# A change to a kernel

A Trainium2 kernel in Tile. Each change is traced through the code before it is run; then its result is given, and at the end why.

## The inputs

From the reference program:

~~~python
D_MODEL = 1024
BATCH = 1
SEQ = 256
DEPTH = 2
EPS = 1e-6
NEG_BIG = -1e30
CONV_A_WIDTH = D_MODEL
CONV_A_K = 3
ATTN_HEADS = 16
HEAD_DIM = 64
ATTN_WIDTH = ATTN_HEADS * HEAD_DIM
ROT_DIM = HEAD_DIM // 4
ROPE_THETA = 500000.0
DILATED_PATTERNS = ((128, 1), (512, 4), (2048, 16))
Q_BLOCK = 128
SSD_EXPAND = 2
SSD_WIDTH = SSD_EXPAND * D_MODEL
SSD_HEAD_DIM = 64
SSD_HEADS = SSD_WIDTH // SSD_HEAD_DIM
SSD_GROUPS = 4
SSD_STATE = 128
SSD_CONV_K = 5
SSD_CHUNK = 128
SSD_CONV_DIM = SSD_WIDTH + 2 * SSD_GROUPS * SSD_STATE
N_BRANCH = 3
D_FF = 4 * D_MODEL
IN_SIZES = (3 * CONV_A_WIDTH, 3 * ATTN_WIDTH, SSD_WIDTH, SSD_CONV_DIM, 2 * SSD_HEADS, N_BRANCH * D_MODEL)
D_IN_PROJ = 3 * CONV_A_WIDTH + 3 * ATTN_WIDTH + SSD_WIDTH + SSD_CONV_DIM + 2 * SSD_HEADS + N_BRANCH * D_MODEL
kernel_name = "hybrid_conv_dilattn_ssd_encoder"
_drawn_inputs = setup_inputs
def setup_inputs(seed: int = 0) -> dict:
    key = jax.random.key(seed)
    ks = jax.random.split(key, 20)
    f32 = jnp.float32
    nrm = lambda k, shape, scale: jax.random.normal(k, shape, f32) * scale
    x = jax.random.normal(ks[0], (BATCH, SEQ, D_MODEL), f32)
    offsets = jax.random.randint(ks[1], (BATCH, 1), 0, 1024, dtype=jnp.int32)
    positions = offsets + jnp.arange(SEQ, dtype=jnp.int32)[None, :]
    dt_init = jnp.exp(jax.random.uniform(ks[9], (DEPTH, 2, SSD_HEADS), f32, math.log(1e-3), math.log(1e-1)))
    return {
        "x": x,
        "positions": positions,
        "mix_norm_w": 1.0 + nrm(ks[2], (DEPTH, D_MODEL), 0.02),
        "w_in": nrm(ks[3], (DEPTH, D_MODEL, D_IN_PROJ), D_MODEL ** -0.5),
        "conv_a_w": nrm(ks[4], (DEPTH, CONV_A_K, CONV_A_WIDTH), CONV_A_K ** -0.5),
        "w_a_out": nrm(ks[5], (DEPTH, CONV_A_WIDTH, D_MODEL), CONV_A_WIDTH ** -0.5),
        "w_b_out": nrm(ks[6], (DEPTH, ATTN_WIDTH, D_MODEL), ATTN_WIDTH ** -0.5),
        "ssd_conv_w": nrm(ks[7], (DEPTH, SSD_CONV_K, SSD_CONV_DIM), SSD_CONV_K ** -0.5),
        "ssd_conv_b": nrm(ks[8], (DEPTH, SSD_CONV_DIM), 0.02),
        "ssd_a_log": jnp.log(jax.random.uniform(ks[10], (DEPTH, 2, SSD_HEADS), f32, 1.0, 16.0)),
        "ssd_dt_bias": dt_init + jnp.log(-jnp.expm1(-dt_init)),
        "ssd_d": 1.0 + nrm(ks[11], (DEPTH, SSD_HEADS), 0.02),
        "ssd_norm_w": 1.0 + nrm(ks[12], (DEPTH, SSD_WIDTH), 0.02),
        "w_c_out": nrm(ks[13], (DEPTH, SSD_WIDTH, D_MODEL), SSD_WIDTH ** -0.5),
        "w_o": nrm(ks[14], (DEPTH, D_MODEL, D_MODEL), D_MODEL ** -0.5),
        "mlp_norm_w": 1.0 + nrm(ks[15], (DEPTH, D_MODEL), 0.02),
        "w_ff1": nrm(ks[16], (DEPTH, D_MODEL, D_FF), D_MODEL ** -0.5),
        "w_ff2": nrm(ks[17], (DEPTH, D_FF, D_MODEL), D_FF ** -0.5),
        "final_norm_w": 1.0 + nrm(ks[18], (D_MODEL,), 0.02),
    }
def setup_inputs(seed=0):
    import zlib
    import numpy as np
    out = dict(_drawn_inputs(seed))
    spreads = {}
    factors = {'ssd_conv_b': 3.032, 'ssd_d': 8.0, 'ssd_norm_w': 4.662, 'final_norm_w': 2.91}
    for name, (base, spread) in spreads.items():
        noise = np.random.default_rng([zlib.crc32(name.encode()), seed]).standard_normal(out[name].shape)
        drawn = base * np.exp(spread * noise) if base else spread * noise
        out[name] = __import__('jax').numpy.asarray(drawn.astype(out[name].dtype))
    for name, factor in factors.items():
        out[name] = (out[name] * factor).astype(out[name].dtype)
    return out
~~~

## The kernel

This version passes the check below.

~~~python
import heapq
import math
from contextlib import ExitStack
import numpy as np
import concourse.bass as bass
import concourse.tile as tile
from concourse import mybir
from concourse._compat import with_exitstack
F32 = mybir.dt.float32
F32R = mybir.dt.float32r
I32 = mybir.dt.int32
AF = mybir.ActivationFunctionType
ALU = mybir.AluOpType
PSUM = bass.MemoryType.PSUM
P = 128
D = 1024
S = 256
DEPTH = 2
KT = 8
HEADS = 16
FF = 4 * D
EPS = 1e-6
C_MIXW, C_MLPW, C_CONVA, C_SCW, C_SCB, C_SNW, C_SD, C_DTB, C_ALOG, C_SGN = (
    0, 8, 16, 40, 160, 184, 200, 216, 217, 218)
NSMALL = 219
K_ID, K_CNT, K_TRI, K_MSK, K_INVF, K_ROT, K_ROTC, K_RSGN = (
    0, 128, 640, 1152, 1408, 1409, 1410, 1411)
NCONST = 1412
SWAP = [j + 8 if j < 8 else j - 8 if j < 16 else j for j in range(32)]
TWO_PI = 2.0 * math.pi
PRIO_W = 300
T2 = 4
ATT_DELAY = 5
SSD_EVERY = 3
CUM_BUFS = 4
Y_DELAY = 6
SSD_RESUME = 5
SSD_START = 4
GN_DELAY = 9, 9
GN_DELAY2 = 6, 5
def _bits(v, n):
    m, e = math.frexp(v)
    return math.ldexp(round(m * 2.0**n), e - n)
PI_1 = _bits(TWO_PI, 11)
PI_2 = _bits(TWO_PI - PI_1, 11)
PI_3 = TWO_PI - PI_1 - PI_2
class Slots:
    def __init__(self):
        self.now, self.seq, self.heap = 0, 0, []
    def launch(self, job, delay=0):
        heapq.heappush(self.heap, (self.now + delay, self.seq, job))
        self.seq += 1
    def tick(self):
        self.now += 1
        while self.heap and self.heap[0][0] <= self.now:
            _, seq, job = heapq.heappop(self.heap)
            d = next(job, None)
            if d is not None:
                heapq.heappush(self.heap, (self.now + max(d, 1), seq, job))
    def until(self, done):
        while not done():
            assert self.heap
            self.tick()
@with_exitstack
def trunk_kernel(ctx: ExitStack, tc: tile.TileContext, xT, pos, wst, wdt, small, fin, consts, out):
    nc = tc.nc
    PE, ACT, DVE, POOL = nc.tensor, nc.scalar, nc.vector, nc.gpsimd
    cpool = ctx.enter_context(tc.tile_pool(name="cpool", bufs=1))
    b8 = ctx.enter_context(tc.tile_pool(name="b8", bufs=11))
    wraw = ctx.enter_context(tc.tile_pool(name="wraw", bufs=4))
    wspl = ctx.enter_context(tc.tile_pool(name="wspl", bufs=3))
    tmp = ctx.enter_context(tc.tile_pool(name="tmp", bufs=1))
    dram = ctx.enter_context(tc.tile_pool(name="dram", bufs=1, space=bass.MemoryType.DRAM))
    psp = ctx.enter_context(tc.tile_pool(name="psp", bufs=1, space=PSUM))
    ctx.enter_context(tc.manual_schedule(engines={mybir.EngineType.PE}))
    x = cpool.tile([P, KT, S], F32, name="x")
    cst = cpool.tile([P, NCONST], F32, name="cst")
    sm = [cpool.tile([P, NSMALL], F32, name=f"sm{l}") for l in range(DEPTH)]
    posi = tmp.tile([P, S], I32, name="posi", tag="rt3")
    FIRST = 10**6
    with tc.high_priority(offset=FIRST):
        nc.scalar.dma_start(sm[0], small[0])
    for c2, rank in enumerate((0, 2, 4, 5)):
        with tc.high_priority(offset=FIRST - 10000 * rank):
            nc.sync.dma_start(x[:, 2 * c2 : 2 * c2 + 2, :], xT[:, 2 * c2 : 2 * c2 + 2, :])
    with tc.high_priority(offset=FIRST - 60000):
        nc.sync.dma_start(cst, consts)
    nc.gpsimd.dma_start(posi, pos.to_broadcast([P, S]))
    nc.gpsimd.dma_start(sm[1], small[1])
    ident = cst[:, K_ID : K_ID + 128]
    cntm = cst[:, K_CNT : K_CNT + 512].rearrange("p (q k) -> p q k", q=2)
    tri = cst[:, K_TRI : K_TRI + 512].rearrange("p (j l) -> p j l", j=4)
    ones = cpool.tile([P, 2], F32, name="ones")
    POOL.memset(ones, 1.0)
    epsc = cpool.tile([P, 1], F32, name="epsc")
    POOL.memset(epsc, EPS)
    msk = cst[:, K_MSK : K_MSK + 256].rearrange("p (d l) -> p d l", d=2)
    cosT = cpool.tile([P, S], F32, name="cosT")
    sinT = cpool.tile([P, S], F32, name="sinT")
    def bank(tag, bufs):
        return psp.tile([P, 512], F32, name=tag, tag=tag, bufs=bufs)
    def mmbank():
        return bank("mm", 4)
    def big(name, dt=F32R):
        return b8.tile([P, 8, 256], dt, name=name, tag="b8")
    def t2k(name):
        return tmp.tile([P, 2, 256], F32, name=name, tag="t2", bufs=T2)
    def halves(ps):
        return ps.rearrange("p (h s) -> p h s", h=2)
    slots = Slots()
    tick = slots.tick
    class Stream:
        def __init__(self, l):
            self.l, self.i = l, 0
        def load(self, src):
            rank = {(0, 1): 1, (0, 2): 3}.get((self.l, self.i))
            with tc.high_priority(offset=FIRST - 10000 * rank if rank else PRIO_W):
                raw = wraw.tile([P, 1024], F32, name="raw")
                nc.sync.dma_start(raw, src)
            with tc.high_priority(offset=PRIO_W):
                wh = wspl.tile([P, 1024], F32R, name="wh")
                wl = wspl.tile([P, 1024], F32R, name="wl")
                n = 512 if rank else 1024
                for i in range(0, 1024, n):
                    split_to(wh[:, i : i + n], wl[:, i : i + n], raw[:, i : i + n])
            return wh, wl
        def next(self):
            p, h = divmod(self.i, 2)
            self.i += 1
            return self.load(wst[self.l, p][:, h * 1024 : h * 1024 + 1024])
    def split_to(dst_h, dst_l, src):
        ACT.copy(dst_h, src)
        DVE.tensor_tensor(dst_l, src, dst_h.bitcast(F32), ALU.subtract)
    def product(ps, w, r, kts=range(8), first=True, last=True):
        wh, wl = (t.rearrange("p (k c) -> p k c", k=8) for t in w)
        rh, rl = r
        for kt in kts:
            PE.matmul(ps, wh[:, kt, :], rh[:, kt, :], start=first and kt == kts[0], stop=False,
                      skip_group_check=True)
            PE.matmul(ps, wh[:, kt, :], rl[:, kt, :], start=False, stop=False, skip_group_check=True)
            PE.matmul(ps, wl[:, kt, :], rh[:, kt, :], start=False, stop=last and kt == kts[-1],
                      skip_group_check=True)
            if kt % 4 == 3:
                tick()
    def chunks(st, n, r, kbs=None):
        ps = mmbank()
        for h in range(n):
            if kbs is None:
                product(ps[:, h * 256 : h * 256 + 256], st.next(), r)
            else:
                for kb in range(kbs):
                    product(ps[:, h * 256 : h * 256 + 256], st.next(), r[kb], range(8), kb == 0, kb == kbs - 1)
        return halves(ps)[:, 0:n, :]
    class Pairs:
        def __init__(self, name, n):
            self.t = [big(f"{name}{i}").rearrange("p (k q) s -> p k q s", q=2) for i in range(n)]
        def both(self, kt):
            return self.t[kt // 4][:, kt % 4].rearrange("p q s -> p (q s)")
        def part(self, kt, q, n=1):
            return self.t[kt // 4][:, kt % 4 : kt % 4 + n, q, :]
        def parts(self):
            return [(t[:, :, 0, :], t[:, :, 1, :]) for t in self.t]
    def crossed(st, r, kbs=1):
        ps = mmbank()
        for kb in range(kbs):
            wh, wl = (t.rearrange("p (k c) -> p k c", k=8) for t in st.next())
            for k in range(8):
                kt = 8 * kb + k
                PE.matmul(ps, wh[:, k, :], r.both(kt), start=kt == 0, stop=False, skip_group_check=True)
                PE.matmul(ps[:, 0:256], wl[:, k, :], r.part(kt, 0)[:, 0, :], start=False,
                          stop=kt == 8 * kbs - 1, skip_group_check=True)
                if k % 4 == 3:
                    tick()
        return ps
    def wide(st, r, sink, lag=0):
        rows = sum(h.shape[1] for h, _ in r)
        per = r[0][0].shape[1]
        for c in range(2):
            ps = [mmbank(), mmbank()]
            n = rows // 2
            ws = {}
            order = [(i, t) for i in range(n) for t in range(2)]
            for i, t in sorted(order, key=lambda a: (a[0] + lag * a[1], a[1])):
                if t == 0:
                    ws[i] = [t_.rearrange("p (k c) -> p k c", k=2) for t_ in st.next()]
                wh, wl = ws[i] if t == 0 else ws.pop(i)
                us = slice(t * 128, t * 128 + 128)
                for k in range(2):
                    kt = 2 * i + k
                    rh, rl = (t_[:, kt % per, us] for t_ in r[kt // per])
                    PE.matmul(ps[t], rh, wh[:, k, :], start=kt == 0, stop=False)
                    PE.matmul(ps[t], rh, wl[:, k, :], start=False, stop=False)
                    PE.matmul(ps[t], rl, wh[:, k, :], start=False, stop=kt == rows - 1)
                if i == n - 1:
                    sink(t, c, ps[t])
                tick()
    def half(tile_, t, c):
        v_ = tile_.rearrange("p a b -> p (a b)").rearrange("p (t c) -> p t c", t=2)
        return v_[:, t, c * 512 : c * 512 + 512]
    GROUPS = [(0, 2), (2, 2), (4, 2), (6, 1), (7, 1)]
    class Squares:
        def __init__(self):
            self.acc = tmp.tile([P, 2, 256], F32, name="sqa", bufs=2)
            self.n = 0
        def add(self, c):
            n = c.shape[1]
            if self.n == 0:
                assert n == 2
                ACT.activation(self.acc, c, AF.Square)
            else:
                sq = t2k("sq")
                ACT.activation(sq[:, 0:n, :], c, AF.Square)
                a = self.acc[:, 0:n, :]
                DVE.tensor_tensor(a, a, sq[:, 0:n, :], ALU.add)
            self.n += n
        def mean(self, n, sqrt):
            a = self.acc[:, 0, :]
            DVE.tensor_tensor(a, a, self.acc[:, 1, :], ALU.add)
            ps = bank("pt", 1)
            for t in range(2):
                PE.matmul(ps[:, t : t + 1], a[:, t * 128 : t * 128 + 128], ones[:, 0:1],
                          start=True, stop=True)
            ms = tmp.tile([P, 2], F32, name="ms", bufs=2)
            rs = tmp.tile([P, 2], F32, name="rs", bufs=2)
            if sqrt:
                ACT.activation(ms, ps[:, 0:2], AF.Sqrt, bias=epsc, scale=1.0 / n)
            else:
                DVE.tensor_scalar(ms, ps[:, 0:2], 1.0 / n, EPS, ALU.mult, ALU.add)
            DVE.reciprocal(rs, ms)
            return rs
    def bcast_tokens(rs):
        ps = bank("pt", 1)
        for t in range(2):
            PE.matmul(ps[:, t * 128 : t * 128 + 128], rs[:, t : t + 1].to_broadcast([P, P]), ident,
                      start=True, stop=True)
        return ps[:, 0:256]
    def scaled_split(dst, kt, wcol):
        h, lo = (dst.part(kt, q)[:, 0, :] for q in range(2)) if isinstance(dst, Pairs) else (
            t[:, kt, :] for t in dst)
        ACT.activation(h, x[:, kt, :], AF.Copy, scale=wcol)
        DVE.scalar_tensor_tensor(lo, x[:, kt, :], wcol, h.bitcast(F32), ALU.mult, ALU.subtract)
    def rotary_tables():
        pf = tmp.tile([P, S], F32, name="pf", tag="rt0")
        DVE.tensor_copy(pf, posi)
        ang = tmp.tile([P, S], F32, name="ang", tag="rt1")
        DVE.tensor_scalar(ang, pf, cst[:, K_INVF : K_INVF + 1], None, ALU.mult)
        MAG = 1.5 * 2.0**23
        k = tmp.tile([P, S], F32, name="rk", tag="rt2")
        DVE.tensor_scalar(k, ang, 1.0 / TWO_PI, MAG, ALU.mult, ALU.add)
        DVE.tensor_scalar(k, k, MAG, None, ALU.subtract)
        kh = tmp.tile([P, S], F32, name="rkh", tag="rt3")
        MAG2 = MAG * 4096.0
        DVE.tensor_scalar(kh, k, MAG2, None, ALU.add)
        DVE.tensor_scalar(kh, kh, MAG2, None, ALU.subtract)
        kl = tmp.tile([P, S], F32, name="rkl", tag="rt0")
        DVE.tensor_tensor(kl, k, kh, ALU.subtract)
        for kk, c in ((kh, PI_1), (kl, PI_1), (kh, PI_2), (kl, PI_2), (k, PI_3)):
            DVE.scalar_tensor_tensor(ang, kk, -c, ang, ALU.mult, ALU.add)
        lim = 3.1415925
        DVE.tensor_scalar(ang, ang, lim, -lim, ALU.min, ALU.max)
        sn = tmp.tile([P, S], F32, name="sn", tag="rt2")
        ACT.activation(sn, ang, AF.Sin)
        DVE.tensor_scalar(sinT, sn, cst[:, K_RSGN : K_RSGN + 1], None, ALU.mult)
        DVE.scalar_tensor_tensor(ang, ang, -1.0, ang, ALU.mult, ALU.max)
        DVE.tensor_scalar(ang, ang, -1.0, math.pi / 2, ALU.mult, ALU.add)
        cs = tmp.tile([P, S], F32, name="cs", tag="rt3")
        ACT.activation(cs, ang, AF.Sin)
        DVE.tensor_scalar(cosT, cs, cst[:, K_ROT : K_ROT + 1], cst[:, K_ROTC : K_ROTC + 1], ALU.mult, ALU.add)
    def final(st, r, r2):
        xt = big("xtok", F32).rearrange("p a b -> p (a b)").rearrange("p (t c) -> p t c", t=2)
        fw = big("finw", F32)[:, 0:4, :].rearrange("p a b -> p (a b)")
        nc.gpsimd.dma_start(fw, fin.to_broadcast([P, D]))
        ssq = tmp.tile([P, 2, 2], F32, name="ssq")
        ms = tmp.tile([P, 2], F32, name="msf")
        rs = tmp.tile([P, 2], F32, name="rsf")
        def turn_x():
            for t in range(2):
                for q in range(2):
                    tp = bank("s", 2)
                    for k in range(4):
                        PE.transpose(tp[:, k * 128 : k * 128 + 128],
                                     x[:, 4 * q + k, t * 128 : t * 128 + 128], ident)
                    ACT.copy(xt[:, t, q * 512 : q * 512 + 512], tp)
                    yield 1
        def sink(t, c, ps):
            h = slice(c * 512, c * 512 + 512)
            xv = xt[:, t, h]
            with tc.high_priority(offset=PRIO_W):
                DVE.scalar_tensor_tensor(xv, ps, r2[:, t : t + 1], xv, ALU.mult, ALU.add)
                sq = t2k("sq").rearrange("p a b -> p (a b)")
                ACT.activation(sq, xv, AF.Square, accum_out=ssq[:, t, c : c + 1])
                DVE.tensor_tensor(xv, xv, fw[:, h], ALU.mult)
            if c == 0:
                if t == 0:
                    load_sqrt(ssq[:, 0, 0:1])
                return
            s1 = ssq[:, t, 0:1]
            DVE.tensor_tensor(s1, s1, ssq[:, t, 1:2], ALU.add)
            ACT.activation(ms[:, t : t + 1], s1, AF.Sqrt, bias=epsc, scale=1.0 / D)
            DVE.reciprocal(rs[:, t : t + 1], ms[:, t : t + 1])
            ACT.activation(xt[:, t, 0:512], xt[:, t, 0:512], AF.Copy, scale=rs[:, t : t + 1])
            nc.scalar.dma_start(out[:, t, 0:512], xt[:, t, 0:512])
            DVE.tensor_scalar(xt[:, t, 512:1024], xt[:, t, 512:1024], rs[:, t : t + 1], None, ALU.mult)
            nc.sync.dma_start(out[:, t, 512:1024], xt[:, t, 512:1024])
        slots.launch(turn_x(), 2)
        wide(st, r, sink, 1)
        return None, None
    def layer(l, xw, squares):
        prm = sm[l]
        def col(c):
            return prm[:, c : c + 1]
        st = Stream(l)
        done = set()
        oy_free = [0]
        uh, ul = u = big("uh"), big("ul")
        norm = {}
        def norm_job():
            norm["rs"] = rs = squares.mean(D, True)
            yield 3
            pn = bcast_tokens(rs)
            for kt in range(KT):
                uf = tmp.tile([P, S], F32, name="uf", tag="cacc", bufs=4)
                DVE.scalar_tensor_tensor(uf, x[:, kt, :], col(C_MIXW + kt), pn, ALU.mult, ALU.mult)
                split_to(uh[:, kt, :], ul[:, kt, :], uf)
            if l == 0:
                rotary_tables()
            done.add("u")
        slots.launch(norm_job(), 3)
        v = big("v", F32)
        vv = v.rearrange("p a b -> p (a b)").rearrange("p (t c) -> p t c", t=2)
        def v_sink(t, c, ps):
            slots.until(lambda: "rs" in norm)
            ACT.activation(half(v, t, c), ps, AF.Copy, scale=norm["rs"][:, t : t + 1])
        wide(st, [xw], v_sink)
        assert "u" in done
        ssd = {}
        def dt_job(ps):
            r_ = tmp.tile([P, S], F32, name="dt_r", tag="rt0")
            DVE.tensor_scalar(r_, ps, col(C_DTB), None, ALU.add)
            ab = tmp.tile([P, S], F32, name="dt_ab", tag="rt1")
            DVE.scalar_tensor_tensor(ab, r_, -1.0, r_, ALU.mult, ALU.max)
            ex = tmp.tile([P, S], F32, name="dt_ex", tag="rt2")
            ACT.activation(ex, ab, AF.Exp, scale=-1.0)
            zero = tmp.tile([P, 1], F32, name="zero")
            dtcol = tmp.tile([P, 1], F32, name="dtcol")
            DVE.tensor_scalar(zero, ab[:, 0:1], 0.0, None, ALU.min)
            ACT.activation(dtcol, col(C_ALOG), AF.Exp, bias=zero)
            DVE.tensor_tensor(dtcol, dtcol, col(C_SGN), ALU.mult)
            DVE.tensor_scalar(ab, ex, 2.0, None, ALU.add)
            rc = tmp.tile([P, S], F32, name="dt_rc", tag="rt3")
            DVE.reciprocal(rc, ab)
            DVE.tensor_tensor(ex, ex, rc, ALU.mult)
            w_ = tmp.tile([P, S], F32, name="dt_w", tag="rt1")
            DVE.tensor_tensor(w_, ex, ex, ALU.mult)
            pl = tmp.tile([P, S], F32, name="dt_p", tag="rt3")
            DVE.tensor_scalar(pl, w_, 1.0 / 15.0, None, ALU.mult)
            for c in (13.0, 11.0, 9.0, 7.0, 5.0, 3.0):
                DVE.scalar_tensor_tensor(pl, pl, 1.0 / c, w_, ALU.add, ALU.mult)
            DVE.scalar_tensor_tensor(pl, pl, 1.0, ex, ALU.add, ALU.mult)
            DVE.tensor_scalar(r_, r_, 0.0, None, ALU.max)
            DVE.scalar_tensor_tensor(pl, pl, 2.0, r_, ALU.mult, ALU.add)
            DVE.tensor_scalar(pl, pl, dtcol, None, ALU.mult)
            yield 16
            tp = bank("pt", 1)
            for t in range(2):
                PE.transpose(tp[:, t * 128 : t * 128 + 128], pl[:, t * 128 : t * 128 + 128], ident)
            tpv = tp[:, 0:256].rearrange("p (t c) -> p t c", t=2)
            dtt = tmp.tile([P, 2, 128], F32, name="dtt", tag="rt2")
            DVE.tensor_scalar(dtt[:, :, 0:64], tpv[:, :, 0:64], 1.18e-38, None, ALU.max)
            DVE.tensor_copy(dtt[:, :, 64:128], tpv[:, :, 64:128])
            lnd = tmp.tile([P, 2, 64], F32, name="lnd")
            ACT.activation(lnd, dtt[:, :, 0:64], AF.Ln)
            yield 6
            pc = bank("pt", 1)
            pcv = pc[:, 0:128].rearrange("p (t c) -> p t c", t=2)
            for t in range(2):
                for d in range(2):
                    PE.matmul(pcv[:, t, d * 32 : d * 32 + 32], tri[:, 2 * d + t, :],
                              dtt[:, t, 64 + d * 32 : 96 + d * 32], start=True, stop=True)
            bs = tmp.tile([P, 2, 64], F32, name="bs")
            DVE.tensor_tensor(bs, lnd, pcv, ALU.subtract)
            cum = tmp.tile([P, 2, 64], F32, name="cum", tag="rt1")
            DVE.tensor_copy(cum, pcv)
            yield 10
            tp = bank("pt", 1)
            for t in range(2):
                PE.transpose(tp[0:64, t * 128 : t * 128 + 128], cum[:, t, :], ident)
            cumT = tmp.tile([64, S], F32, name="cumT", tag="rt3")
            ACT.copy(cumT, tp[0:64, 0:256])
            cumd = dram.tile([32, 2, S], F32, name="cumd", bufs=2)
            for d in range(2):
                nc.sync.dma_start(cumd[:, 1 - d, :], cumT[32 * d : 32 * d + 32, :])
            ssd["bs"], ssd["cum"] = bs, cumd
        ps = mmbank()[:, 0:256]
        product(ps, st.load(wdt[l]), u)
        slots.launch(dt_job(ps))
        xs = [big(f"xs{i}", F32) for i in range(2)]
        def xsr(ct):
            return xs[ct // 8][:, ct % 8, :]
        def conv5(raw, ps, wct):
            acc = tmp.tile([P, S], F32, name="cacc", bufs=4)
            wc = C_SCW + 5 * wct
            ACT.activation(acc, ps, AF.Identity, bias=col(C_SCB + wct), scale=col(wc + 2))
            for j in (0, 1, 3, 4):
                lo, hi = max(0, 2 - j), min(S, S + 2 - j)
                DVE.scalar_tensor_tensor(acc[:, lo:hi], raw[:, lo + j - 2 : hi + j - 2], col(wc + j),
                                         acc[:, lo:hi], ALU.mult, ALU.add)
            ACT.activation(raw, acc, AF.Silu)
        def decays(h):
            cr = tmp.tile([P, 4, P], F32, name="cr", bufs=CUM_BUFS)
            nc.scalar.dma_start(cr.rearrange("p (d t) l -> p d (t l)", d=2),
                              ssd["cum"][h : h + 1].to_broadcast([P, 2, S]))
            return cr
        def heads(ct):
            return [decays(2 * ct + j) for j in range(2)] if ct < 16 else None
        ahead = []
        def ssd_pair(g, hp, xt, cb, ar, crs):
            bs = ssd["bs"]
            ct = 4 * g + hp
            av = []
            for j in range(2):
                h = 2 * ct + j
                cr = crs[j]
                a = ar[(2 * ct + j) % len(ar)]
                av.append(a)
                lg = tmp.tile([P, 2, P], F32, name="lg", tag="cacc", bufs=4)
                POOL.tensor_tensor(lg, cr[:, 0::3, :], msk, ALU.add)
                DVE.tensor_tensor(cr[:, 1:3, :], cr[:, 1:3, :], msk, ALU.add)
                for t in range(2):
                    ACT.activation(lg[:, t, :], lg[:, t, :], AF.Exp,
                                   bias=bs[:, t, 32 * (1 - t) + h : 32 * (1 - t) + h + 1])
                for t in range(2):
                    ACT.activation(a[:, t * 256 : t * 256 + 256],
                                   cr[:, 2 - 2 * t : 4 - 2 * t, :].rearrange("p t l -> p (t l)"), AF.Exp,
                                   bias=bs[:, t, 32 * t + h : 32 * t + h + 1])
                ad = a.rearrange("p (q l) -> p q l", q=4)[:, 0::3, :]
                DVE.tensor_tensor(ad, ad, lg, ALU.add)
                DVE.tensor_tensor(a, a, cb, ALU.mult)
            ahead.append(heads(ct + 2))
            yield Y_DELAY
            while slots.now < oy_free[0]:
                yield 1
            oy_free[0] = slots.now + 2
            py = bank("oy", 1)
            for t in range(2):
                for j in range(2):
                    PE.matmul(py[j * 64 : j * 64 + 64, 0:256],
                              xt[:, t, hp * 128 + j * 64 : hp * 128 + j * 64 + 64],
                              av[j][:, t * 256 : t * 256 + 256], start=t == 0, stop=t == 1)
            xv = xsr(ct)
            DVE.scalar_tensor_tensor(xv, xv, col(C_SD + ct), py[:, 0:256], ALU.mult, ALU.add)
            done.add(("y", ct))
        def ssd_job():
            ar4 = big("ar", F32).rearrange("p (b c) s -> p b (c s)", b=4)
            ar2 = tmp.tile([P, 2, 512], F32, name="ar2")
            ar = [ar4[:, i, :] for i in range(4)] + [ar2[:, i, :] for i in range(2)]
            ahead.extend(heads(ct) for ct in range(2))
            for g in range(4):
                bc = bcs[g]
                xt = tmp.tile([P, 2, 512], F32, name="xt", bufs=2)
                cb = tmp.tile([P, 512], F32, name="cb", bufs=2)
                for t in range(2):
                    tx = bank("pt", 1)
                    for j in range(4):
                        PE.transpose(tx[:, j * 128 : j * 128 + 128],
                                     xsr(4 * g + j)[:, t * 128 : 128 + t * 128], ident)
                    with tc.high_priority(offset=PRIO_W):
                        ACT.copy(xt[:, t, :], tx)
                    if t == 0:
                        pb = bank("s", 2)
                        for i in range(2):
                            PE.matmul(pb[:, i * 256 : i * 256 + 256], bc[:, 0, i * 128 : i * 128 + 128],
                                      bc[:, 1, :], start=True, stop=True)
                        with tc.high_priority(offset=PRIO_W):
                            ACT.copy(cb, pb)
                        yield 1
                for hp in range(4):
                    while "qk" in done and ("att", SSD_RESUME) not in done:
                        yield 1
                    slots.launch(ssd_pair(g, hp, xt, cb, ar, ahead.pop(0)), 1)
                    yield SSD_EVERY
        bcs = []
        ah, al = big("ah"), big("al")
        for g in range(4):
            bc = tmp.tile([P, 2, 256], F32, name="bc", bufs=4)
            bcs.append(bc)
            y = chunks(st, 2, u)
            ACT.copy(bc, y)
            conv5(bc[:, 0, :], y[:, 0, :], 16 + g)
            conv5(bc[:, 1, :], y[:, 1, :], 20 + g)
            av = []
            for q in range(2):
                t_ = t2k("ca")
                ACT.copy(t_, chunks(st, 2, u))
                av.append(t_)
                c0 = 4 * g + 2 * q
                y = chunks(st, 2, u)
                ACT.copy(xs[c0 // 8][:, c0 % 8 : c0 % 8 + 2, :], y)
                for h in range(2):
                    conv5(xsr(c0 + h), y[:, h, :], c0 + h)
            bgt, ca = av
            cx = t2k("cx")
            DVE.tensor_tensor(cx, chunks(st, 2, u), ca, ALU.mult)
            for h in range(2):
                wc = C_CONVA + 3 * (2 * g + h)
                DVE.tensor_scalar(ca[:, h, :], cx[:, h, :], col(wc + 1), None, ALU.mult)
                DVE.scalar_tensor_tensor(ca[:, h, 1:S], cx[:, h, 0 : S - 1], col(wc), ca[:, h, 1:S],
                                         ALU.mult, ALU.add)
                DVE.scalar_tensor_tensor(ca[:, h, 0 : S - 1], cx[:, h, 1:S], col(wc + 2), ca[:, h, 0 : S - 1],
                                         ALU.mult, ALU.add)
            DVE.tensor_tensor(ca, ca, bgt, ALU.mult)
            split_to(ah[:, 2 * g : 2 * g + 2, :], al[:, 2 * g : 2 * g + 2, :], ca)
        slots.launch(ssd_job(), SSD_START)
        mix = big("mix", F32)
        def gate(dst):
            wide(st, [u], lambda t, c, ps: ACT.activation(half(dst, t, c), ps, AF.Tanh, scale=0.5))
        ga = big("ga", F32)
        gate(ga)
        wide(st, [(ah, al)], lambda t, c, ps: DVE.scalar_tensor_tensor(
            half(mix, t, c), half(ga, t, c), 1.0, ps, ALU.add, ALU.mult))
        bh, bl = big("bh"), big("bl")
        scr = big("scr", F32).rearrange("p (b c) s -> p b c s", b=4)
        def attention(c, qk):
            scs, prts = [], []
            sps = [bank("s", 2), bank("s", 2)]
            for t in range(2):
                for j in range(2):
                    rows = slice(j * 64, j * 64 + 64)
                    PE.matmul(sps[j][:, t * 256 : t * 256 + 256], qk[rows, 0, t * 128 : t * 128 + 128],
                              qk[rows, 1, :], start=True, stop=True)
            for j, sp in enumerate(sps):
                sc = scr[:, (2 * c + j) % 4]
                scs.append(sc)
                mx = tmp.tile([P, 2], F32, name="mx", bufs=4)
                den = tmp.tile([P, 2], F32, name="den", bufs=4)
                rden = tmp.tile([P, 2], F32, name="rden", bufs=4)
                for t in range(2):
                    DVE.tensor_tensor_reduce(sc[:, t, :], sp[:, t * 256 : t * 256 + 256], cntm[:, t, :],
                                             1.0, -3.0e38, ALU.add, ALU.max, mx[:, t : t + 1])
                DVE.tensor_scalar(mx, mx, -0.125, None, ALU.mult)
                for t in range(2):
                    ACT.activation(sc[:, t, :], sc[:, t, :], AF.Exp, bias=mx[:, t : t + 1], scale=0.125,
                                   accum_out=den[:, t : t + 1])
                DVE.reciprocal(rden, den)
                for t in range(2):
                    ACT.activation(sc[:, t, :], sc[:, t, :], AF.Copy, scale=rden[:, t : t + 1])
            yield 2
            yield 3
            for j in range(2):
                tp = bank("pt", 1)
                for kb in range(2):
                    for t in range(2):
                        PE.transpose(tp[:, kb * 256 + t * 128 : kb * 256 + t * 128 + 128],
                                     scs[j][:, t, kb * 128 : kb * 128 + 128], ident)
                prt = tmp.tile([P, 512], F32, name="prt", bufs=2)
                prts.append(prt)
                with tc.high_priority(offset=PRIO_W):
                    ACT.copy(prt, tp)
                yield 2 + j
            while slots.now < oy_free[0]:
                yield 1
            oy_free[0] = slots.now + 2
            po = bank("oy", 1)
            for kb in range(2):
                for j in range(2):
                    hd = 2 * c + j
                    PE.matmul(po[j * 64 : j * 64 + 64, 0:256], vv[:, kb, hd * 64 : hd * 64 + 64],
                              prts[j][:, kb * 256 : kb * 256 + 256], start=kb == 0, stop=kb == 1)
            with tc.high_priority(offset=PRIO_W):
                ACT.copy(bh[:, c, :], po[:, 0:256])
                DVE.tensor_tensor(bl[:, c, :], po[:, 0:256], bh[:, c, :].bitcast(F32), ALU.subtract)
            done.add(("att", c))
            if c == 7:
                done.add("attention")
        done.add("qk")
        cosb = cosT.unsqueeze(1).to_broadcast([P, 2, 256])
        sinb = sinT.unsqueeze(1).to_broadcast([P, 2, 256])
        for c in range(8):
            psv = chunks(st, 2, u)
            qk = tmp.tile([P, 2, 256], F32, name="qk", bufs=2)
            sw = t2k("sw")
            DVE.tensor_tensor(qk, psv, cosb, ALU.mult)
            DVE.stream_shuffle(sw, psv, SWAP)
            DVE.tensor_tensor(sw, sw, sinb, ALU.mult)
            DVE.tensor_tensor(qk, qk, sw, ALU.add)
            slots.launch(attention(c, qk), ATT_DELAY)
        def gated_add(g_):
            def sink(t, c, ps):
                th, m = half(g_, t, c), half(mix, t, c)
                DVE.scalar_tensor_tensor(th, th, 1.0, ps, ALU.add, ALU.mult)
                DVE.tensor_tensor(m, m, th, ALU.add)
            return sink
        gb = big("gb", F32)
        gate(gb)
        slots.until(lambda: "attention" in done)
        wide(st, [(bh, bl)], gated_add(gb))
        ch = [big(f"ch{i}") for i in range(2)]
        cl = [big(f"cl{i}") for i in range(2)]
        def group_norm(g, xg, sq):
            last = g == 3
            with tc.high_priority(offset=2 * PRIO_W if last else 0):
                rs = sq.mean(512, True)
            yield GN_DELAY2[last]
            with tc.high_priority(offset=2 * PRIO_W if last else 0):
                pn = bcast_tokens(rs)
                for j in range(4):
                    ct = 4 * g + j
                    xv = xg[:, j, :]
                    DVE.scalar_tensor_tensor(xv, xv, col(C_SNW + ct), pn, ALU.mult, ALU.mult)
                    split_to(ch[ct // 8][:, ct % 8, :], cl[ct // 8][:, ct % 8, :], xv)
            done.add(("norm", g))
        for g in range(4):
            xg = xs[g // 2][:, (4 * g) % 8 : (4 * g) % 8 + 4, :]
            sq = Squares()
            for q in range(2):
                sz = t2k("sz")
                ACT.activation(sz, chunks(st, 2, u), AF.Silu)
                slots.until(lambda: ("y", 4 * g + 2 * q + 1) in done and ("y", 4 * g + 2 * q) in done)
                xq = xg[:, 2 * q : 2 * q + 2, :]
                DVE.tensor_tensor(xq, xq, sz, ALU.mult)
                sq.add(xq)
            slots.launch(group_norm(g, xg, sq), GN_DELAY[g == 3])
        gc = big("gc", F32)
        gate(gc)
        slots.until(lambda: ("norm", 3) in done)
        mh, ml = big("mh"), big("ml")
        mixv = mix.rearrange("p a b -> p (a b)").rearrange("p (t c) -> p t c", t=2)
        def turn(kt, n):
            tp = bank("s", 2)
            for k in range(n):
                for t in range(2):
                    PE.transpose(tp[:, k * 256 + t * 128 : k * 256 + t * 128 + 128],
                                 mixv[:, t, (kt + k) * 128 : (kt + k) * 128 + 128], ident)
            tv = halves(tp)[:, 0:n, :]
            with tc.high_priority(offset=2 * PRIO_W):
                ACT.mul(mh[:, kt : kt + n, :], tv, 0.5)
                DVE.scalar_tensor_tensor(ml[:, kt : kt + n, :], tv, 0.5, mh[:, kt : kt + n, :].bitcast(F32),
                                         ALU.mult, ALU.subtract)
        def turn_job(c):
            for k in range(2):
                turn(4 * c + 2 * k, 2)
                yield 1
            done.add(("mix", c))
        add_c = gated_add(gc)
        def c_sink(t, c, ps):
            with tc.high_priority(offset=2 * PRIO_W if c else 0):
                add_c(t, c, ps)
            if t == 1 and c == 0:
                slots.launch(turn_job(0), 6)
        wide(st, [(ch[0], cl[0]), (ch[1], cl[1])], c_sink, 1)
        xm = Pairs("xm", 2)
        sq = Squares()
        m = mh, ml
        head = [st.next() for _ in range(3)]
        ps = [mmbank(), mmbank()]
        outs = [ps[i // 2][:, (i % 2) * 256 : (i % 2) * 256 + 256] for i in range(4)]
        for i in range(2):
            product(outs[i], head[i], m, range(0, 4), i == 0, False)
        turn(4, 2)
        turn(6, 2)
        product(outs[2], head[2], m, range(0, 4), True, False)
        for i in range(2):
            product(outs[i], head[i], m, range(4, 8), False, True)
        for c0, n in GROUPS:
            if c0 == 0:
                y = halves(ps[0])
            elif c0 == 2:
                product(outs[2], head[2], m, range(4, 8), False, True)
                product(outs[3], st.next(), m)
                y = halves(ps[1])
            else:
                y = chunks(st, n, m)
            xv = x[:, c0 : c0 + n, :]
            DVE.tensor_tensor(xv, xv, y, ALU.add)
            for kt in range(c0, c0 + n):
                scaled_split(xm, kt, col(C_MLPW + kt))
            sq.add(xv)
        last = l + 1 == DEPTH
        r2 = {}
        def mlp_norm():
            rs = sq.mean(D, False)
            if last:
                r2["t"] = rs
            else:
                yield 3
                r2["c"] = tmp.tile([P, S], F32, name="r2", tag="rt0")
                ACT.copy(r2["c"], bcast_tokens(rs))
        slots.launch(mlp_norm(), 4)
        sr = Pairs("sr", 8)
        for c2 in range(16):
            r1 = t2k("r1")
            for h in range(2):
                ps = crossed(st, xm)
                ACT.copy(r1[:, h, :], ps[:, 256:512])
                DVE.tensor_tensor(r1[:, h, :], r1[:, h, :], ps[:, 0:256], ALU.add)
            hs, ls = (sr.part(2 * c2, q, 2) for q in range(2))
            DVE.scalar_tensor_tensor(r1, r1, 0.0, r1, ALU.max, ALU.mult)
            ACT.copy(hs, r1)
            DVE.tensor_tensor(ls, r1, hs.bitcast(F32), ALU.subtract)
        assert r2
        if last:
            return final(st, sr.parts(), r2["t"])
        nxt = big("xwh"), big("xwl")
        squares = Squares()
        for c0, n in GROUPS:
            t2 = t2k("t2")[:, 0:n, :]
            for h in range(n):
                ps = crossed(st, sr, 4)
                ACT.copy(t2[:, h, :], ps[:, 256:512])
                DVE.tensor_tensor(t2[:, h, :], t2[:, h, :], ps[:, 0:256], ALU.add)
            DVE.tensor_tensor(t2, t2, r2["c"].unsqueeze(1).to_broadcast([P, n, 256]), ALU.mult)
            xv = x[:, c0 : c0 + n, :]
            DVE.tensor_tensor(xv, xv, t2, ALU.add)
            for kt in range(c0, c0 + n):
                scaled_split(nxt, kt, sm[l + 1][:, C_MIXW + kt : C_MIXW + kt + 1])
            squares.add(xv)
            if c0 == 4:
                load_sqrt(squares.acc[:, 0, 0:1])
        return nxt, squares
    warm = cpool.tile([P, 1], F32, name="warm")
    def load_sqrt(a):
        ACT.activation(warm, a, AF.Sqrt)
    load_sqrt(epsc)
    xw = big("xwh"), big("xwl")
    squares = Squares()
    for c2 in range(4):
        for kt in (2 * c2, 2 * c2 + 1):
            scaled_split(xw, kt, sm[0][:, C_MIXW + kt : C_MIXW + kt + 1])
        squares.add(x[:, 2 * c2 : 2 * c2 + 2, :])
    for l in range(DEPTH):
        xw, squares = layer(l, xw, squares)
def _blocks(w):
    k, n = w.shape
    return w.reshape(k // 1024, 8, P, n // P, P).transpose(3, 0, 2, 1, 4)
def _wide(w):
    k = w.shape[0]
    return list(w.reshape(k // 256, 2, P, 2, 512).transpose(3, 0, 2, 1, 4).reshape(k // 128, P, 1024))
def _weight_stream(w_in, w_a, w_b, w_c, w_o, w1, w2, last):
    seq = []
    oa, oq, oz, ox, og = 0, 3072, 6144, 8192, 11328
    inb = {o: _blocks(w_in[:, o : o + n])[:, 0] for o, n in
           ((oa, 3072), (oq, 2048), (oz, 2048), (ox, 3072))}
    xb, ab = inb[ox], inb[oa]
    seq += _wide(w_in[:, oq + 2048 : oq + 3072])
    for g in range(4):
        seq += [xb[16 + g], xb[20 + g], ab[2 * g], ab[2 * g + 1]]
        seq += [xb[4 * g], xb[4 * g + 1], ab[8 + 2 * g], ab[9 + 2 * g]]
        seq += [xb[4 * g + 2], xb[4 * g + 3], ab[16 + 2 * g], ab[17 + 2 * g]]
    seq += _wide(w_in[:, og : og + 1024]) + _wide(w_a)
    for c in range(8):
        seq += [inb[oq][c], inb[oq][8 + c]]
    seq += _wide(w_in[:, og + 1024 : og + 2048]) + _wide(w_b)
    seq += list(inb[oz]) + _wide(w_in[:, og + 2048 : og + 3072]) + _wide(w_c)
    for w in (w_o, w1) + (() if last else (w2,)):
        wb = _blocks(w)
        for c in range(wb.shape[0]):
            seq += list(wb[c])
    if last:
        seq += _wide(w2)
    n = len(seq)
    out = np.empty((n // 2, P, 2, 1024), np.float32)
    for i, b in enumerate(seq):
        out[i // 2, :, i % 2, :] = b.reshape(P, 1024)
    return out.reshape(n // 2, P, 2048)
def _constants():
    c = np.zeros((P, NCONST), np.float32)
    i = np.arange(P)
    c[:, K_ID : K_ID + 128] = np.eye(P)
    q = np.arange(S)[:, None]
    k = np.arange(S)[None, :]
    cnt = (np.abs(q - k) <= 64).astype(np.int64) + (q % 4 == k % 4) + (q % 16 == k % 16)
    lg = np.where(cnt > 0, 8.0 * np.log(np.maximum(cnt, 1)), -1e30).astype(np.float32)
    c[:, K_CNT : K_CNT + 512] = lg.reshape(2, P, S).transpose(1, 0, 2).reshape(P, 512)
    t, l = i[:, None], i[None, :]
    for j, m in enumerate((-(t > l).astype(np.float32), t <= l, t >= l, -(t < l).astype(np.float32))):
        c[:, K_TRI + 128 * j : K_TRI + 128 * j + 128] = m
    c[:, K_MSK : K_MSK + 128] = np.where(l <= t, 0.0, -1e30)
    c[:, K_MSK + 128 : K_MSK + 256] = np.where(l >= t, 0.0, -1e30)
    inv = np.array([1.0, 0.1939227432012558, 0.03760603070259094, 0.007292664609849453, 0.0014142135623842478,
                    0.00027424818836152554, 5.3182957344688475e-05, 1.0313385246263351e-05], np.float32)
    d = i % 64
    rot = d < 16
    c[:, K_INVF] = np.where(rot, inv[d % 8], 0.0)
    c[:, K_ROT] = rot
    c[:, K_ROTC] = ~rot
    c[:, K_RSGN] = np.where(d < 8, -1.0, np.where(rot, 1.0, 0.0))
    return c
def _cm(v):
    return np.moveaxis(v.reshape(v.shape[:-1] + (-1, P)), -1, 0)
def kernel(**inputs):
    import concourse.bacc as bacc
    from concourse.bass_utils import run_bass_kernel_spmd
    a = {k: np.asarray(v) for k, v in inputs.items()}
    wst = np.stack([
        _weight_stream(a["w_in"][l], a["w_a_out"][l], a["w_b_out"][l], a["w_c_out"][l], a["w_o"][l],
                       a["w_ff1"][l], a["w_ff2"][l], l + 1 == DEPTH) for l in range(DEPTH)])
    dtw = a["w_in"][:, :, 11264:11328]
    dtw = np.concatenate([dtw, dtw], axis=2)
    wdt = np.stack([_blocks(dtw[l])[0, 0].reshape(P, 1024) for l in range(DEPTH)])
    small = np.zeros((DEPTH, P, NSMALL), np.float32)
    for l in range(DEPTH):
        s = small[l]
        s[:, C_MIXW : C_MIXW + 8] = _cm(a["mix_norm_w"][l])
        s[:, C_MLPW : C_MLPW + 8] = _cm(a["mlp_norm_w"][l])
        s[:, C_CONVA : C_CONVA + 24] = _cm(a["conv_a_w"][l]).transpose(0, 2, 1).reshape(P, 24)
        s[:, C_SCW : C_SCW + 120] = _cm(a["ssd_conv_w"][l]).transpose(0, 2, 1).reshape(P, 120)
        s[:, C_SCB : C_SCB + 24] = _cm(a["ssd_conv_b"][l])
        s[:, C_SNW : C_SNW + 16] = _cm(a["ssd_norm_w"][l])
        s[:, C_SD : C_SD + 16] = _cm(np.repeat(a["ssd_d"][l], 64))
        s[:, C_DTB] = np.tile(a["ssd_dt_bias"][l].reshape(64), 2)
        s[64:, C_ALOG] = a["ssd_a_log"][l].reshape(64)
        s[:64, C_SGN] = 1.0
        s[64:, C_SGN] = -1.0
    fin = np.ascontiguousarray(a["final_norm_w"].reshape(1, D))
    xT = np.ascontiguousarray(a["x"][0].T.reshape(KT, P, S).transpose(1, 0, 2))
    pos = np.ascontiguousarray(a["positions"].reshape(1, S))
    feeds = [("xT", xT), ("pos", pos), ("wst", wst), ("wdt", wdt), ("small", small), ("fin", fin),
             ("consts", _constants())]
    nc = bacc.Bacc("TRN2", target_bir_lowering=False, num_devices=1)
    arrays, args = {}, []
    for name, arr in feeds:
        arr = np.ascontiguousarray(arr)
        arrays[f"in_{name}_dram"] = arr
        args.append(nc.dram_tensor(f"in_{name}_dram", arr.shape, mybir.dt.from_np(arr.dtype),
                                   kind="ExternalInput").ap())
    args.append(nc.dram_tensor("out_0_dram", (P, 2, D), F32, kind="ExternalOutput").ap())
    with tile.TileContext(nc) as tc:
        trunk_kernel(tc, *args)
    r = run_bass_kernel_spmd(nc, [arrays], core_ids=[0])
    o = np.asarray(r.results[0]["out_0_dram"]).reshape(P, 2, D)
    return np.ascontiguousarray(o.transpose(1, 0, 2).reshape(1, S, D))
~~~

## The check

Each version is built for the chip and then run in the instruction-level simulator with its race detector on. The run must end, and the outputs must be finite and agree with the reference within bounds. A version can fail by a data race, a semaphore race, a deadlock, NaN or inf, wrong values, a read of memory that it has not written, or a refusal by the build. The simulator fills memory that was never written with NaN and refuses most reads of bytes that still belong to an earlier tile. Tile gives a tile its slot at its first write; tiles of one tag take their slots in the order in which the code first writes them, while other ready work may be reordered; a deadlock over slots is found when the kernel is built.

## Change 1, to the kernel above

~~~diff
--- before.py
+++ after.py
@@ -78,15 +78,15 @@
     sm = [cpool.tile([P, NSMALL], F32, name=f"sm{l}") for l in range(DEPTH)]
     posi = tmp.tile([P, S], I32, name="posi", tag="rt3")
     FIRST = 10**6
-    with tc.high_priority(offset=FIRST):
-        nc.scalar.dma_start(sm[0], small[0])
-    for c2, rank in enumerate((0, 2, 4, 5)):
-        with tc.high_priority(offset=FIRST - 10000 * rank):
-            nc.sync.dma_start(x[:, 2 * c2 : 2 * c2 + 2, :], xT[:, 2 * c2 : 2 * c2 + 2, :])
-    with tc.high_priority(offset=FIRST - 60000):
-        nc.sync.dma_start(cst, consts)
-    nc.gpsimd.dma_start(posi, pos.to_broadcast([P, S]))
-    nc.gpsimd.dma_start(sm[1], small[1])
+    def at(rank):
+        return tc.high_priority(offset=FIRST - 10000 * rank)
+    with at(0):
+        nc.scalar.dma_start(sm[0][:, 0:C_MLPW], small[0][:, 0:C_MLPW])
+    for k in range(0, 8, 2):
+        with at(k):
+            nc.sync.dma_start(x[:, k : k + 2, :], xT[:, k : k + 2, :])
+    with at(8):
+        nc.sync.dma_start(cst[:, K_ID:K_CNT], consts[:, K_ID:K_CNT])
     ident = cst[:, K_ID : K_ID + 128]
     cntm = cst[:, K_CNT : K_CNT + 512].rearrange("p (q k) -> p q k", q=2)
     tri = cst[:, K_TRI : K_TRI + 512].rearrange("p (j l) -> p j l", j=4)
@@ -94,6 +94,12 @@
     POOL.memset(ones, 1.0)
     epsc = cpool.tile([P, 1], F32, name="epsc")
     POOL.memset(epsc, EPS)
+    def held(gate, *loads):
+        for dst, src in loads:
+            POOL.tensor_copy(dst[:, 0:1], gate)
+            nc.gpsimd.dma_start(dst, src)
+    held(x[:, 7, 0:1], (sm[0][:, C_MLPW:NSMALL], small[0][:, C_MLPW:NSMALL]),
+         (cst[:, K_MSK:NCONST], consts[:, K_MSK:NCONST]))
     msk = cst[:, K_MSK : K_MSK + 256].rearrange("p (d l) -> p d l", d=2)
     cosT = cpool.tile([P, S], F32, name="cosT")
     sinT = cpool.tile([P, S], F32, name="sinT")
@@ -113,14 +119,16 @@
         def __init__(self, l):
             self.l, self.i = l, 0
         def load(self, src):
-            rank = {(0, 1): 1, (0, 2): 3}.get((self.l, self.i))
-            with tc.high_priority(offset=FIRST - 10000 * rank if rank else PRIO_W):
-                raw = wraw.tile([P, 1024], F32, name="raw")
-                nc.sync.dma_start(raw, src)
-            with tc.high_priority(offset=PRIO_W):
+            rank = {(0, 1): 1, (0, 2): 3, (0, 3): 5}.get((self.l, self.i))
+            n = 512 if rank else 1024
+            raw = wraw.tile([P, 1024], F32, name="raw")
+            for i in range(0, 1024, n):
+                with at(rank + i // 512) if rank else tc.high_priority(offset=PRIO_W):
+                    q = nc.scalar if rank == 1 and i == 0 else nc.sync
+                    q.dma_start(raw[:, i : i + n], src[:, i : i + n])
+            with at(rank) if rank else tc.high_priority(offset=PRIO_W):
                 wh = wspl.tile([P, 1024], F32R, name="wh")
                 wl = wspl.tile([P, 1024], F32R, name="wl")
-                n = 512 if rank else 1024
                 for i in range(0, 1024, n):
                     split_to(wh[:, i : i + n], wl[:, i : i + n], raw[:, i : i + n])
             return wh, wl
@@ -323,9 +331,10 @@
                 DVE.scalar_tensor_tensor(uf, x[:, kt, :], col(C_MIXW + kt), pn, ALU.mult, ALU.mult)
                 split_to(uh[:, kt, :], ul[:, kt, :], uf)
             if l == 0:
-                rotary_tables()
+                held(uh[:, 7, 0:1].bitcast(F32), (posi, pos.to_broadcast([P, S])),
+                     (cst[:, K_CNT:K_MSK], consts[:, K_CNT:K_MSK]), (sm[1], small[1]))
             done.add("u")
-        slots.launch(norm_job(), 3)
+        slots.launch(norm_job(), 3 if l else 7)
         v = big("v", F32)
         vv = v.rearrange("p a b -> p (a b)").rearrange("p (t c) -> p t c", t=2)
         def v_sink(t, c, ps):
@@ -391,6 +400,8 @@
             for d in range(2):
                 nc.sync.dma_start(cumd[:, 1 - d, :], cumT[32 * d : 32 * d + 32, :])
             ssd["bs"], ssd["cum"] = bs, cumd
+            if l == 0:
+                rotary_tables()
         ps = mmbank()[:, 0:256]
         product(ps, st.load(wdt[l]), u)
         slots.launch(dt_job(ps))
@@ -721,11 +732,17 @@
     def load_sqrt(a):
         ACT.activation(warm, a, AF.Sqrt)
     load_sqrt(epsc)
+    zeros = tmp.tile([P, S], F32, name="zeros", tag="rt0")
+    DVE.memset(zeros, 0.0)
+    idle = bank("s", 2)
+    for i in range(5):
+        PE.matmul(idle[:, 0:256], zeros[:, 0:128], zeros, start=True, stop=True)
     xw = big("xwh"), big("xwl")
     squares = Squares()
+    for kt in range(KT):
+        with at(kt):
+            scaled_split(xw, kt, sm[0][:, C_MIXW + kt : C_MIXW + kt + 1])
     for c2 in range(4):
-        for kt in (2 * c2, 2 * c2 + 1):
-            scaled_split(xw, kt, sm[0][:, C_MIXW + kt : C_MIXW + kt + 1])
         squares.add(x[:, 2 * c2 : 2 * c2 + 2, :])
     for l in range(DEPTH):
         xw, squares = layer(l, xw, squares)
~~~

### Trace

1. The diff in order.
 - Loads: `sm[0]` is loaded only for columns 0:8, `cst` only for 0:128. `x` still arrives in four pair loads. The whole-tile loads of `cst`, `posi` and `sm[1]` are gone from the start.
 - `held`: a Pool copy of a gate into column 0 of a destination, then a Pool-queue DMA over it. First use: `sm[0]` 8:219 and `cst` 1152:1412.
 - `load`: ranks for stream items 1, 2, 3 of layer 0, in two 512-column halves, one on the Activation queue.
 - `norm_job`: `rotary_tables()` gives way to `held` for `posi` (tag `rt3`), `cst` 128:1152 and `sm[1]`. Launch delay is 7 at layer 0.
 - `dt_job`: `rotary_tables()` is called at its end for layer 0.
 - Setup: `zeros` (tag `rt0`), `idle` (bank tag `s`), five matmuls, and `scaled_split` under priorities.

2. Are all parts of `cst` and `sm[0]` written before their reads? `cst` is covered by 0:128, 1152:1412 and 128:1152, which is all 1412 columns. `sm[0]` is covered by 0:8 and 8:219. `K_INVF`=1408 lies in the early part, and `tri` (640 to 1151) is written in `norm_job`, traced before `dt_job` reads it. `cntm` is read later still. `C_MIXW` takes columns 0 to 7. No column is missing.

3. Are the `held` operands legal? `POOL.tensor_copy(dst[:, 0:1], gate)` has [P,1] on both sides, `x[:, 7, 0:1]` or `uh[:, 7, 0:1].bitcast(F32)`, all in SBUF. For `posi` the output is int32 and the input fp32, a converting copy, and the DMA then overwrites the column. The DMA after it overlaps the copied column, so Tile records the write-after-write and orders them. The int32 DMA of `pos` does not cast.

4. Does `load` index properly? For item 1, `n` is 512 and the halves 0:512 and 512:1024 get ranks 1 and 2. Items 2 and 3 get 3, 4 and 5, 6. Other items have `n`=1024, one trip, and the conditional picks `PRIO_W`. `st.load(wdt[0])` comes with `self.i`=8, so it has no rank. The halves cover `raw` in full before `split_to`.

5. Does the delay of 7 leave `rs` and `u` in time? The wide loop for `v` ticks 16 times, 8 for each `c`. At `c`=0 the sink for `t`=0 is reached after 6 ticks; `slots.until` ticks once more, the job runs at 7 and sets `norm["rs"]`. It resumes at 10 and adds `"u"`. `assert "u" in done` holds, and `product(ps, st.load(wdt[l]), u)` follows.

6. Do `zeros` and `idle` hold up? `zeros` is memset before the matmuls and its last reader is the fifth. All five use `start=True, stop=True` on columns 0:256 of one `s` bank; nothing reads it, and the bank is released after the fifth. `zeros` leaves `rt0` before `dt_r` wants it.

7. Who holds slot `rt3`, and when? Pool `tmp` has `bufs=1`, so `rt3` is one slot. `posi = tmp.tile([P, S], I32, name="posi", tag="rt3")` gets it at its first write, now the Pool copy in `norm_job`, traced at tick 10 of layer 0. `dt_job` is launched only after `assert "u" in done`, so its tiles come later in order. Tiles of `rt3` by first write: `posi`, `dt_rc`, `dt_p`, `cumT`, then `rkh` and `cs`.

8. When is `posi` released? Its sole reader is `DVE.tensor_copy(pf, posi)` in `rotary_tables`. Before the change that call stood in `norm_job`, before any `dt_job` tile. Now it stands after `ssd["bs"], ssd["cum"] = bs, cumd`, past all of `dt_job`. So `DVE.reciprocal(rc, ab)`, the first write of `dt_rc`, needs the slot of a tile whose reader is traced later. Can the reader be moved ahead by the scheduler, since other ready work may be reordered?

9. The reader writes `pf`, tag `rt0`, also one slot. The order of first writes in `rt0` is `zeros`, `dt_r`, `pf`. `dt_r` is written by `DVE.tensor_scalar(r_, ps, col(C_DTB), ...)`, and `pf` may not take the slot before it, nor until its last reader has run. That last reader is `DVE.scalar_tensor_tensor(pl, pl, 2.0, r_, ALU.mult, ALU.add)`. There `pl` is `dt_p`, tag `rt3`, which comes after `dt_rc`, and its value passes through `ex` multiplied by `rc`.

10. The ring is closed: `dt_rc` waits for `posi` to be released; `posi` waits for the copy into `pf`; `pf` waits for `dt_r` to be released; `dt_r` waits for the read with `pl`; `pl` waits for `dt_rc`. No member depends on engine timing or priorities, so no reordering breaks it.

11. Could another slot serve? `posi`, `dt_rc`, `dt_p`, `cumT` and `rkh` all name `rt3`, and `dt_r` and `pf` name `rt0`, with no `bufs` override of the pool's 1. The PE manual schedule also stands behind it, since the transposes in `dt_job` need `pl`. Other places: `sm[1]` is first read at the end of layer 0, after its held load, so it is ordered.

12. Weighing: the new loads, ranks, warm-up matmuls and delay all close. The slot cycle over `rt3` and `rt0` is certain on every schedule and is met while slots are being allocated, before the simulator could run anything. The forecast is a deadlock found at the build.

Verdict before the run: it deadlocks (chance of passing: 3 in 100).

### Result

The version deadlocked.

~~~text
DeadlockException: Deadlock detected!
Tile pf_1025 (needed by I-1026, InstTensorCopy from kernel.py::252) is waiting for a slot of tag 'rt0' of pool 'tmp' (bufs=1); all of that tag's slots are held by dt_r_405.
Tile dt_rc_417 (needed by I-418, InstReciprocal from kernel.py::360) is waiting for a slot of tag 'rt3' of pool 'tmp' (bufs=1); all of that tag's slots are held by posi_81.
Tile wh_811 (needed by I-813, InstTensorCopy from kernel.py::140) is waiting for a slot of tag 'wh' (without tag= or offset=, a tile's tag is its name) of pool 'wspl' (bufs=3); all of that tag's slots are held by wh_696, wh_734, wh_781.
Tile raw_967 (needed by I-968, InstDMACopy from kernel.py::128) is waiting for a slot of tag 'raw' (without tag= or offset=, a tile's tag is its name) of pool 'wraw' (bufs=4); all of that tag's slots are held by raw_809, raw_860, raw_890, raw_937.
If the tiles on a line above must be live at the same time, raise bufs= for their tag or give some of them another tag.
  line 844, in kernel: with tile.TileContext(nc) as tc:
~~~

## Trying a fix

Step 10 already found this ring. In the message, pf_1025 lacks the rt0 slot held by dt_r_405, and dt_rc_417 lacks the rt3 slot held by posi_81; the wh and raw lines are weight tiles of the stream. The first write of posi can follow cumT.

~~~diff
--- before.py
+++ after.py
@@ -332,6 +332,6 @@
                 split_to(uh[:, kt, :], ul[:, kt, :], uf)
             if l == 0:
-                held(uh[:, 7, 0:1].bitcast(F32), (posi, pos.to_broadcast([P, S])),
-                     (cst[:, K_CNT:K_MSK], consts[:, K_CNT:K_MSK]), (sm[1], small[1]))
+                held(uh[:, 7, 0:1].bitcast(F32), (cst[:, K_CNT:K_MSK], consts[:, K_CNT:K_MSK]),
+                     (sm[1], small[1]))
             done.add("u")
         slots.launch(norm_job(), 3 if l else 7)
@@ -402,4 +402,5 @@
             ssd["bs"], ssd["cum"] = bs, cumd
             if l == 0:
+                held(bs[:, 0, 0:1], (posi, pos.to_broadcast([P, S])))
                 rotary_tables()
         ps = mmbank()[:, 0:256]
~~~

The order in rt3 becomes dt_rc, dt_p, cumT, posi, rkh, cs, and each reader is traced before the next tile's first write, so the ring opens. The gate bs is [P, 1], fp32 and finite. The tables still precede the qk loop by dozens of ticks. No space is added, whereas a separate 1 KiB tag would leave almost nothing by a count of the pools. A fault hidden behind the deadlock is the remaining risk. Chance of passing: 88 in 100.

The patched version passed the check.

The pass confirms that the ring over `rt3` and `rt0` is gone and hid no second fault that the check finds; the patched version was not run on a chip. The patch cures the fault for the check and keeps the deferred loads. It gives up an overlap: the load of `posi` can no longer run beside `dt_job`'s arithmetic, and starts only after `bs` is written and the DMAs out of `cumT` are done. The separate tag of the forecast was not tried, and the forecast's words that it would leave almost nothing are too hopeful: with each tile padded to 32 bytes per partition the pools take 212,000 of about 212,800 bytes, so by that count 1,024 more would not fit.

## Why change 1 failed

In a one-slot tag, a tile's last reader must not depend on a tile that comes later in that tag. The rule comes from the order in which Tile hands out slots: by first write, in the order of the code.

The kernel before the change called `rotary_tables()` in `norm_job`, so `posi` was read before `dt_rc` was traced. The `wh` and `raw` waits are likely fallout: the manually ordered PE stops behind `pl`, so weight tiles are not consumed.

On a chip. The build stops while the instructions are being ordered, so no program exists and nothing reaches a chip.

The trace in hindsight. Steps 7 to 10 decided it and hold. Recounted: the `v` loop ticks 16 times, the `until` adds one at 7, and the norm job resumes at 10; the `cst` loads cover 0:128, 128:1152 and 1152:1412. The result settles step 8's question whether reordering could bring the reader forward: it could not. The trace did not name the `wh` and `raw` waits, which likely follow from the PE order that step 11 mentions. The deadlocked build ran nothing of steps 2 to 6; the pass of the patched version agrees with them, though its gate for `posi` is `bs` and no longer `uh`.

To carry over. When a change moves the last reader of a tile in a one-slot tag to a later place, list the tiles of that tag first written in between, and check whether that reader waits on any of them, through its inputs, through the slot that its output needs or through a fixed engine order. With more slots in the tag, the same check applies to the later tile that needs this tile's slot.
